# A change to a kernel

A Trainium2 kernel in raw Bass. Each change is traced through the code before it is run; then its result is given, and at the end why.

## The inputs

From the reference program:

~~~python
D_MODEL = 1024
BATCH = 1
SEQ = 512
DEPTH = 2
HEAD_DIM = 64
N_GROUPS = 4
GROUP_WIDTH = D_MODEL // N_GROUPS
D_MIX = N_GROUPS * GROUP_WIDTH
A_Q_HEADS = GROUP_WIDTH // HEAD_DIM
A_KV_HEADS = 2
D_Q_HEADS = GROUP_WIDTH // HEAD_DIM
D_KV_HEADS = 2
B_HEADS = GROUP_WIDTH // HEAD_DIM
C_HEADS = GROUP_WIDTH // HEAD_DIM
CONV_WIDTH = 3
WINDOW = 128
BLOCK = 128
GRID_W = 64
AXIS_DIM = HEAD_DIM // 2
ROPE_THETA = 10000.0
D_FF = 4 * D_MODEL
LN_EPS = 1e-5
RMS_EPS = 1e-6
DN_ALPHA = (2 * DEPTH) ** 0.25
DN_BETA = (8 * DEPTH) ** -0.25
NEG_INF = -1e30
SPLIT_SIZES = (
    A_Q_HEADS * HEAD_DIM, A_KV_HEADS * HEAD_DIM, A_KV_HEADS * HEAD_DIM,
    GROUP_WIDTH, GROUP_WIDTH, GROUP_WIDTH,
    GROUP_WIDTH,
    D_Q_HEADS * HEAD_DIM, D_KV_HEADS * HEAD_DIM, D_KV_HEADS * HEAD_DIM,
)
D_IN_PROJ = 2048
kernel_name = 'hymba_style_hybrid_encoder'
_drawn_inputs = setup_inputs
def setup_inputs(seed: int = 0) -> dict:
    key = jax.random.key(seed)
    ks = jax.random.split(key, 16)
    f32 = jnp.float32
    nrm = lambda k, shape: jax.random.normal(k, shape, dtype=f32)
    return {
        'x': nrm(ks[0], (BATCH, SEQ, D_MODEL)),
        'ln_in_g': 1.0 + 0.02 * nrm(ks[1], (D_MODEL,)),
        'ln_in_b': 0.02 * nrm(ks[2], (D_MODEL,)),
        'w_in': nrm(ks[3], (DEPTH, D_MODEL, D_IN_PROJ)) * D_MODEL ** -0.5,
        'conv_w': nrm(ks[4], (DEPTH, CONV_WIDTH, GROUP_WIDTH)) * CONV_WIDTH ** -0.5,
        'sink': 0.5 * nrm(ks[5], (DEPTH, A_Q_HEADS)),
        'qn_g': 1.0 + 0.02 * nrm(ks[6], (DEPTH, HEAD_DIM)),
        'kn_g': 1.0 + 0.02 * nrm(ks[7], (DEPTH, HEAD_DIM)),
        'grp_g': 1.0 + 0.02 * nrm(ks[8], (DEPTH, D_MIX)),
        'w_out': nrm(ks[9], (DEPTH, D_MIX, D_MODEL)) * (D_MIX ** -0.5) * DN_BETA,
        'ln1_g': 1.0 + 0.02 * nrm(ks[10], (DEPTH, D_MODEL)),
        'ln1_b': 0.02 * nrm(ks[11], (DEPTH, D_MODEL)),
        'w1': nrm(ks[12], (DEPTH, D_MODEL, D_FF)) * (D_MODEL ** -0.5) * DN_BETA,
        'w2': nrm(ks[13], (DEPTH, D_FF, D_MODEL)) * (D_FF ** -0.5) * DN_BETA,
        'ln2_g': 1.0 + 0.02 * nrm(ks[14], (DEPTH, D_MODEL)),
        'ln2_b': 0.02 * nrm(ks[15], (DEPTH, D_MODEL)),
    }
def setup_inputs(seed=0):
    import zlib
    import numpy as np
    out = dict(_drawn_inputs(seed))
    spreads = {}
    factors = {'sink': 8.0, 'qn_g': 8.0, 'kn_g': 8.0, 'grp_g': 5.751}
    for name, (base, spread) in spreads.items():
        noise = np.random.default_rng([zlib.crc32(name.encode()), seed]).standard_normal(out[name].shape)
        drawn = base * np.exp(spread * noise) if base else spread * noise
        out[name] = __import__('jax').numpy.asarray(drawn.astype(out[name].dtype))
    for name, factor in factors.items():
        out[name] = (out[name] * factor).astype(out[name].dtype)
    return out
~~~

## The kernel

This version passes the check below. Parts that the changes do not touch are left out, as marked.

~~~python
import math
from contextlib import ExitStack
import numpy as np
import concourse.bass as bass
from concourse import mybir
F32 = mybir.dt.float32
F32R = mybir.dt.float32r
ALU = mybir.AluOpType
ACT = mybir.ActivationFunctionType
AX_X = mybir.AxisListType.X
P = 128
D_MODEL = 1024
SEQ = 512
DEPTH = 2
HEAD_DIM = 64
GROUP = 256
# ... lines 17 to 26 left out
KT = D_MODEL // P
BANK = 512
BLOCK = 2048
RAW = 2
RING = 4
# ... lines 32 to 51 left out
QK = GROUP + P
QK_HEADS = QK // HEAD_DIM
UNITS = 32
# ... lines 55 to 57 left out
PER_LAYER = dict(
# ... lines 59 to 63 left out
    rope_cos=TOK, rope_sin=2 * TOK, qk_roped=2 * TOK, tk_copied=2 * TOK, aq_hi=4, aq_lo=4, bu_copied=2,
    conv_step=8, conv_out=2, group_square=4, square_added=2, square_sum=2,
# ... lines 66 to 72 stand in the diff
    return 2 * kv + j
def gain_column(b, j):
    return COL_GRP + 2 + j if b == IN_BLOCKS + 1 else COL_HEADS + 2 * (b - IN_BLOCKS - 2) + j
def unit(u):
    qb, j, kv = (u % 16) // 4, (u // 2) % 2, u % 2
    if u >= 16:
        return True, j, kv, qb, 0, TOK
    return False, j, kv, qb, max(0, qb - 1), min(TOK, qb + 2)
STAGES = 4
PAIRS = UNITS // 2
EARLY = 3
def pair(p):
# ... lines 85 to 92 stand in the diff
for _g in range(3):
    SIDE_STEPS.update({4 * _g + _t: w_items(_g, _t, _t + 1) for _t in range(TOK)})
# ... lines 95 to 100 left out
def sides_of(step):
    return range(FIRST_OF[step], FIRST_OF[step] + len(SIDE_STEPS[step])) if step in SIDE_STEPS else ()
# ... lines 103 to 108 left out
def build(nc, x_in, w_in, cols_in, rows_in, qk_gain_in, rope_in, dist_in, dft_in, head_dft_in, ident_first_in, out):
    ctx = ExitStack()
    with ctx:
        sems = {}
# ... lines 113 to 117 left out
        def place(name, shape, dt=F32, at=None):
            size = 4 * math.prod(shape[1:])
            offset = top[0] if at is None else at
            t = nc.alloc_sbuf_tensor_at(name, list(shape), dt, offset=offset)
            if at is None:
                top[0] += (size + 31) // 32 * 32
                assert top[0] <= nc.sbuf_usable_end, (name, top[0])
            return t, offset
        x, _ = place("x", [P, TOK, D_MODEL])
        h_hi, at_hi = place("h_hi", [P, KT, SEQ], F32R)
        h_lo, at_lo = place("h_lo", [P, KT, SEQ], F32R)
        mix_hi, _ = place("mix_hi", [P, KT, SEQ], F32R, at=at_hi)
        mix_lo, _ = place("mix_lo", [P, KT, SEQ], F32R, at=at_lo)
        w_raw, _ = place("w_raw", [P, RAW, BLOCK])
        w_hi, _ = place("w_hi", [P, RING, BLOCK], F32R)
        w_lo, _ = place("w_lo", [P, RING, BLOCK], F32R)
        hid_hi, at_hid = place("hid_hi", [P, HALF_KT, 7, HALF_TOK], F32R)
        hid_lo, _ = place("hid_lo", [P, HALF_KT, 7, HALF_TOK], F32R)
# ... lines 136 to 142 left out
        tk = share("tk", [P, TOK, GROUP + P])
        qkr = share("qkr", [P, TOK, QK])
        dv = share("dv", [P, TOK, P])
        dq_odd = share("dq_odd", [P, 2, SEQ], F32R)
        ak_twice, _ = place("ak_twice", [P, TOK, GROUP], at=rest[0])
        dq = share("dq", [P, 2, SEQ])
        dq_lo, _ = place("dq_lo", [P, 2, SEQ], F32R, at=rest[0] - 4 * 2 * SEQ)
        dk_twice, _ = place("dk_twice", [P, TOK, GROUP], at=rest[0])
        dk_lo = share("dk_lo", [P, 2, SEQ], F32R)
        pT = share("pT", [P, 2, BANK])
        y, at_y = place("y", [P, 2, SEQ])
        at_bz = rest[0] + 4 * (STAGES - 1) * BANK
        bz, _ = place("bz", [P, 2, SEQ], F32, at=at_bz)
        stage = share("stage", [P, STAGES, BANK])
        rest[0] = at_bz + 4 * 2 * SEQ
        head_out, _ = place("head_out", [P, 2, GROUP], F32, at=at_bz + 4 * SEQ)
        at_bo = rest[0]
        bo = share("bo", [P, 2, SEQ])
        dq_even, _ = place("dq_even", [P, 2, SEQ], F32R, at=at_bo)
        dk_hi, _ = place("dk_hi", [P, 2, SEQ], F32R, at=at_hid + 4 * TOK * (GROUP + P))
        co, _ = place("co", [P, 2, SEQ], F32, at=at_lo + 4 * 4 * SEQ)
        ak_hi, _ = place("ak_hi", [P, 2, SEQ], F32R, at=at_hi + 4 * 6 * SEQ)
        ak_lo, _ = place("ak_lo", [P, 2, SEQ], F32R, at=at_lo + 4 * 6 * SEQ)
        sqg, _ = place("sqg", [P, 2, SEQ], F32, at=at_y)
        at_sqd = rest[0]
        sqd = share("sqd", [P, 2, QK])
        rope_a = share("rope_a", [P, QK])
# ... lines 170 to 175 stand in the diff
        hid_sum, _ = place("hid_sum", [P, 4, HALF_TOK], F32, at=at_rows)
        qk_gain, _ = place("qk_gain", [P, QK])
        cols, _ = place("cols", [P, N_COLS])
        folded = share("folded", [P, TOK, GROUP])
        dist = share("dist", [P, 3 * P])
        dft, _ = place("dft", [P, TOK // 2, SEQ], F32, at=at_third)
        rope, _ = place("rope", [P, 2, TOK, HEAD_DIM], F32, at=at_third + 4 * (TOK // 2) * SEQ)
        head_dft, _ = place("head_dft", [P, 2, P], F32, at=at_third + 4 * ((TOK // 2) * SEQ + 2 * TOK * HEAD_DIM))
        ident_first, _ = place("ident_first", [P, P + 2 * KT])
        ident, first = ident_first[:, 0:P], ident_first[:, P:P + 2 * KT]
        ones, _ = place("ones", [P, 1])
        half_neg, _ = place("half_neg", [P, TOK * QK_HEADS])
        bn, _ = place("bn", [P, TOK, 2, 6])
        moments, _ = place("moments", [P, TOK, 2])
        row_sum, _ = place("row_sum", [P, 5])
        neg_mean, _ = place("neg_mean", [P, 5])
        row_square, _ = place("row_square", [P, 5])
        var_eps, _ = place("var_eps", [P, TOK])
        rstd, _ = place("rstd", [P, TOK])
        qk_ss, _ = place("qk_ss", [P, TOK, QK_HEADS])
        qk_r, _ = place("qk_r", [P, TOK, QK_HEADS])
        mean_sq, _ = place("mean_sq", [P, 4, TOK])
        group_r, _ = place("group_r", [P, 4, TOK])
        mx, _ = place("mx", [P, 2])
        neg_mx, _ = place("neg_mx", [P, 2])
        p_sum, _ = place("p_sum", [P, 2, 4])
# ... lines 202 to 208 stand in the diff
        w_half_landed = [sem(f"w_half_landed{b}") for b in range(RAW)]
        first_kept = sem("first_kept")
# ... lines 211 to 223 left out
        def twice(heads):
            return heads.rearrange("p (h d) -> p h d", h=2).unsqueeze(2).to_broadcast([P, 2, 2, HEAD_DIM])
        def at_(l, name, n):
            return l * PER_LAYER[name] + n
        def wait(eng, l, name, n):
            eng.wait_ge(sems[name], at_(l, name, n))
        def turn_bank(which, t, half):
            return bank[2 * t + half if which else 4 + half]
        def first_row(which, half):
            return bank[(2, 6)[which] + half]
# ... lines 234 to 241 stand in the diff
            return l * PER_LAYER["w_lo"] + c * CHUNK_OPERANDS + (MLP0 + i)
        def raw_of(i):
# ... lines 244 to 248 left out
        def _(sp):
            def load_weights(b, half):
                c = slice(half * BLOCK // 2, (half + 1) * BLOCK // 2)
# ... lines 252 to 254 left out
            for n in range(2):
                c = slice(n * BANK, (n + 1) * BANK)
# ... lines 257 to 325 left out
        def _(pe):
# ... lines 327 to 370 left out
            for l in range(DEPTH):
# ... lines 372 to 388 left out
                def weights_low(t, kts):
                    for kt in kts:
# ... lines 391 to 393 left out
                        done = pe.matmul(dst, t_hi, m_lo, start=False, stop=kt == KT - 1)
# ... lines 395 to 466 left out
                def scores(u):
                    in_d, j, kv, qb, k0, k1 = unit(u)
# ... lines 469 to 474 left out
                    if u >= 2:
                        wait(pe, l, "probs", u - 1)
# ... lines 477 to 480 left out
                    pe.matmul(dst, both, (dk_lo if in_d else ak_lo)[:, kv, k], start=False, stop=True).then_inc(sems["scores"], 1)
# ... lines 482 to 497 left out
                def side(k):
# ... lines 499 to 502 left out
                    else:
                        before = SIDE[k - 2][0]
                        if before == "s":
                            wait(pe, l, "square_mean", kind_before(k - 2, "s") + 1)
# ... lines 507 to 514 left out
                    elif item[0] == "w":
# ... lines 516 to 518 left out
                        if g == 0:
                            wait(pe, l, "mix_lo", 2)
                        elif g == 1:
                            wait(pe, l, "fourier_lo", 2)
                        else:
                            wait(pe, l, "mix_lo", 2 + 4 * (g - 2) + t + 1)
                        for j in range(2):
                            c = 2 * g + j
                            last = three(b[:], mix_hi[:, c, t * P:(t + 1) * P], mix_lo[:, c, t * P:(t + 1) * P],
                                         *w_cols(IN_BLOCKS + g, j, D_MODEL, n * BANK, BANK), j == 0, j == 1)
                        last.then_inc(sems["products"], 1)
                def turn_stream(t):
                    name, n = {1: ("prob_copied", UNITS), 2: ("mix_lo", 10), 3: ("added", 32)}[t]
# ... lines 532 to 534 left out
                for ct in range(2):
                    wait(pe, l, "freq_copied", ct + 1)
                    done = 0
                    for which, n, at in ((0, HALF // 2 + 1, 0), (1, HALF // 2 - 1, HALF + 1), (0, HALF // 2, 1), (1, HALF // 2, HALF)):
                        last = pe.matmul(bank[4 + ct][:, at:at + 2 * n - 1:2], head_dft[:, which, :],
                                         freq[:, ct, done:done + n], start=True, stop=True)
# ... lines 541 to 552 stand in the diff
                    if u >= 2:
                        wait(pe, l, "prob_copied", u - 1)
# ... lines 555 to 600 stand in the diff
                def hidden(m, kt, t0, t1, first, last):
                    s_hi, s_lo = w_cols(m // 2, kt, 2 * P, (m % 2) * P, P)
                    c = slice(t0 * P, t1 * P)
# ... lines 604 to 612 left out
                def half_product(a, b, dst, t, kt, first):
                    q = slice(t * P, (t + 1) * P)
# ... lines 615 to 619 left out
                    done = pe.matmul(bank[dst + t][:], s_lo, m_hi, start=False, stop=stop, skip_group_check=goes_on)
                    if kt == HALF_KT - 1:
                        done.then_inc(sems["products"], 1)
# ... lines 623 to 680 left out
        def _(act):
            act.dma_start(ident_first[:], ident_first_in).then_inc(ident_landed, 16)
            def split_part(l, b, part, raw=None):
                c = slice(part * PART, (part + 1) * PART)
                done = act.copy(w_hi[:, b % RING, c], (w_raw[:, b % RAW, :] if raw is None else raw)[:, c])
# ... lines 686 to 697 left out
            def stream_high(l, which, t, half):
                wait(act, l, "turned", 8 * which + 2 * t + half + 1)
                src, dst = turned_half(which, t, half)
# ... lines 701 to 738 left out
            with act.Fori(0, DEPTH) as l:
# ... lines 740 to 752 left out
                for t in range(TOK):
                    wait(act, l, "products", 4 + t + 1)
                    act.copy(tk[:, t, :], bank[4 + t][:, 0:GROUP + P]).then_inc(sems["tk_copied"], 1)
                    act.copy(ak_twice[:, t, :].rearrange("p (h c d) -> p h c d", h=2, c=2),
                             twice(bank[4 + t][:, GROUP + P:BANK])).then_inc(sems["tk_copied"], 1)
                split(l, 6, 8)
                split(l, 7, 8)
                for j in range(2):
                    wait(act, l, "products", 8 + j + 1)
                    for kv in range(2):
                        own = slice(kv * HEAD_DIM, (kv + 1) * HEAD_DIM)
                        act.activation(aq[own, kv, j, :], bank[j][own, :], ACT.Copy, scale=HEAD_DIM ** -0.5).then_inc(sems["aq_hi"], 1)
                split(l, 8, 10)
                for j in range(2):
                    wait(act, l, "products", 10 + j + 1)
                    act.copy(bz[:, j, :], bank[2 + j][:]).then_inc(sems["bu_copied"], 1)
# ... lines 769 to 772 left out
                def square(j, src):
                    act.activation(sqg[:, j, :], src, ACT.Square).then_inc(sems["group_square"], 1)
                def mix_high(g, j, src):
                    c = 2 * g + j
                    act.activation(mix_hi[:, c, :], src, ACT.Copy, scale=cols[:, COL_GRP + c:COL_GRP + c + 1]).then_inc(sems["mix_hi"], 1)
                def exponents(u):
                    in_d, j, kv, qb, k0, k1 = unit(u)
# ... lines 780 to 783 left out
                    if in_d:
                        wait(act, l, "prob_turned", u - STAGES + 1)
                        act.activation(stage[:, u % STAGES, 0:n], bank[u % 2][:, 0:n], ACT.Exp, bias=bias,
                                       scale=HEAD_DIM ** -0.5, accum_out=p_sum[:, quad, i:i + 1]).then_inc(sems["probs"], 1)
                    else:
# ... lines 789 to 791 left out
                        act.activation(stage[:, u % STAGES, 0:n], stage[:, u % STAGES, 0:n], ACT.Exp, bias=bias,
                                       accum_out=p_sum[:, quad, i:i + 1]).then_inc(sems["probs"], 1)
                wait(act, l, "conv_out", 1)
                square(0, bo[:, 0, :])
                for kv in range(2):
                    wait(act, l, "qk_turned", kv + 1)
                    act.copy(ak_hi[:, kv, :], bank[2 + kv][:]).then_inc(sems["k_hi"], 1)
                wait(act, l, "conv_out", 2)
                square(1, bo[:, 1, :])
                for j in range(2):
                    wait(act, l, "qk_turned", 2 + j + 1)
                    act.copy(dq[:, j, :], bank[j][:]).then_inc(sems["dq_copied"], 1)
                def copy_frequencies(ct):
                    wait(act, l, "freq", ct + 1)
                    wait(act, l, "qk_roped", 2 * TOK)
                    act.copy(freq[:, ct, :], bank[4 + ct][:]).then_inc(sems["freq_copied"], 1)
# ... lines 808 to 814 left out
                for kv in range(2):
                    act.copy(dk_hi[:, kv, :], bank[6 + kv][:]).then_inc(sems["k_hi"], 1)
                exponents(1)
# ... lines 818 to 832 stand in the diff
                        act.wait_ge(w_landed[b % RAW], l * (16 * LANDED[b % RAW]) + 16 * (b // RAW + 1))
                        wait(act, l, "products", released)
                    c = slice(half * BLOCK // 2, (half + 1) * BLOCK // 2)
                    done = act.copy(w_hi[:, b % RING, c], w_raw[:, b % RAW, c])
                    if half == 1:
                        done.then_inc(sems["w_hi"], 1)
                def copy_turned(u):
                    _, _, _, _, k0, k1 = unit(u)
                    wait(act, l, "prob_turned", u + 1)
                    if u >= 2:
                        wait(act, l, "attended", u - 1)
                    act.copy(pT[:, u % 2, 0:(k1 - k0) * P], bank[2 + u % 2][:, 0:(k1 - k0) * P]).then_inc(sems["prob_copied"], 1)
                def stream_high_tile(t):
# ... lines 846 to 853 stand in the diff
                    if p in (0, 1):
                        wait(act, l, "fourier_out", p + 1)
# ... lines 856 to 863 stand in the diff
                        j = p // 2 - 1
                        wait(act, l, "mix_lo", 2)
                        wait(act, l, "dq_copied", j + 1)
                        act.copy(dq_even[:, j, :], dq[:, j, :]).then_inc(sems["dq_hi"], 1)
                        act.copy(dq_odd[:, j, :], dq[:, j, :]).then_inc(sems["dq_hi"], 1)
# ... lines 869 to 871 left out
                        split_half(12, p - 6, 24)
# ... lines 873 to 881 stand in the diff
                    if i:
                        wait(act, l, "row_square", i)
                    wait(act, l, "added", n_added)
                    act.activation(junk, x[:, t, :], ACT.Copy, accum_out=row_sum[:, i:i + 1]).then_inc(sems["row_sum"], 1)
                    wait(act, l, "row_sum", i + 1)
                    act.activation(neg_mean[:, i:i + 1], row_sum[:, i:i + 1], ACT.Copy, scale=-1.0 / D_MODEL).then_inc(sems["neg_mean"], 1)
# ... lines 888 to 895 stand in the diff
                stream_high_tile(2)
                stream_high_tile(3)
                def chunk(c, last):
                    def squared(m):
# ... lines 900 to 908 left out
                        act.activation(y[:, m % 2, :], y[:, m % 2, :], ACT.Square).then_inc(sems["hidden_square"], 1)
                        act.wait_ge(sems["hidden_square"], l * 32 + c * KT + (m + 1))
                    def first_quarter(i):
                        act.copy(hid_hi[:, i, A11, :], y[:, 0, 0:HALF_TOK]).then_inc(sems["hidden_hi"], 1)
                    def other_quarters(i):
                        act.copy(hid_hi[:, i, A12:A22 + 1, :], y[:, 1, :].rearrange("p (a n) -> p a n", a=2)).then_inc(sems["hidden_hi"], 1)
                    def sums(i):
                        act.wait_ge(sems["hidden_sum"], l * (16 * CHUNKS) + c * 16 + 4 * (i + 1))
                        act.copy(hid_hi[:, i, S1:S4 + 1, :], hid_sum[:]).then_inc(sems["hidden_hi"], 1)
# ... lines 918 to 942 left out
                def spread_rows(which):
                    for half in range(2):
                        c = slice(which * D_MODEL + half * BANK, which * D_MODEL + (half + 1) * BANK)
                        act.copy(bank[2 * which + half][:], rows[:, c]).then_inc(rows_spread, 1)
                with act.If(l > DEPTH - 2):
                    act.wait_ge(sems["rows"], 16 * 2 * DEPTH)
# ... lines 949 to 974 left out
        def _(dve):
# ... lines 976 to 1063 left out
            def low_half(l, which, t, half):
                wait(dve, l, "h_hi", 8 * which + 2 * t + half + 1)
                src, dst = turned_half(which, t, half)
# ... lines 1067 to 1110 left out
            with dve.Fori(0, DEPTH) as l:
# ... lines 1112 to 1133 left out
                for t in range(TOK):
# ... lines 1135 to 1138 left out
                    dve.tensor_tensor(rope_a[:].rearrange("p (h d) -> p h d", h=QK_HEADS), heads,
                                      rope[:, 0:1, t, :].to_broadcast([P, QK_HEADS, HEAD_DIM]), ALU.mult).then_inc(sems["rope_cos"], 1)
# ... lines 1141 to 1143 left out
                    for f in range(2):
                        sines = rope[:, 1, t, :].rearrange("p (a f m) -> p a f m", a=2, f=2)[:, :, f, :]
                        for_heads = sines.unsqueeze(1).to_broadcast([P, QK_HEADS, 2, m])
                        src = quarters[:, :, 1 - f, :].rearrange("p (h a) m -> p h a m", a=2)
                        dst = turned[:, :, f, :].rearrange("p (h a) m -> p h a m", a=2)
                        dve.tensor_tensor(dst, src, for_heads, ALU.mult).then_inc(sems["rope_sin"], 1)
                    wait(dve, l, "rope_cos", t + 1)
                    wait(dve, l, "rope_sin", 2 * t + 2)
                    dve.tensor_tensor(qkr[:, t, 0:GROUP], rope_a[:, 0:GROUP], rope_b[:, 0:GROUP], ALU.add).then_inc(sems["qk_roped"], 1)
                    dve.tensor_tensor(dk_twice[:, t, :].rearrange("p (h c d) -> p h c d", h=2, c=2),
                                      twice(rope_a[:, GROUP:QK]), twice(rope_b[:, GROUP:QK]), ALU.add).then_inc(sems["qk_roped"], 1)
# ... lines 1155 to 1170 left out
                for j in range(2):
# ... lines 1172 to 1175 left out
                    dve.tensor_tensor(z, bank[4 + j][:], z, ALU.mult).then_inc(sems["conv_step"], 1)
                    wait(dve, l, "conv_step", 4 * j + 1)
                    dve.tensor_scalar(o, z, tap[1], None, ALU.mult).then_inc(sems["conv_step"], 1)
                    wait(dve, l, "conv_step", 4 * j + 2)
                    dve.scalar_tensor_tensor(out=o[:, 1:SEQ], in0=z[:, 0:SEQ - 1], scalar=tap[0], in1=o[:, 1:SEQ],
                                             op0=ALU.mult, op1=ALU.add).then_inc(sems["conv_step"], 1)
                    wait(dve, l, "conv_step", 4 * j + 3)
                    dve.scalar_tensor_tensor(out=o[:, 0:SEQ - 1], in0=z[:, 1:SEQ], scalar=tap[2], in1=o[:, 0:SEQ - 1],
                                             op0=ALU.mult, op1=ALU.add).then_inc(sems["conv_step"], 1)
                split_gained_half(l, 10, 0)
                split_gained_half(l, 10, 1)
                for j in range(2):
                    wait(dve, l, "products", 14 + j + 1)
                    wait(dve, l, "conv_step", 4 * j + 4)
                    dve.tensor_tensor(bo[:, j, :], bank[6 + j][:], bo[:, j, :], ALU.mult).then_inc(sems["conv_out"], 1)
                for kv in range(2):
                    wait(dve, l, "k_hi", kv + 1)
                    dve.tensor_tensor(ak_lo[:, kv, :], bank[2 + kv][:], ak_hi[:, kv, :].bitcast(F32), ALU.subtract)\
                       .then_inc(sems["k_lo"], 1)
                def mix_low(g, j, src):
                    c = 2 * g + j
                    wait(dve, l, "mix_hi", c + 1)
                    dve.scalar_tensor_tensor(out=mix_lo[:, c, :], in0=src, scalar=cols[:, COL_GRP + c:COL_GRP + c + 1],
# ... lines 1199 to 1228 stand in the diff
                    n = (k1 - k0) * P
                    sl = slice(u % 2, u % 2 + 1)
                    wait(dve, l, "scores", u + 1)
                    if u >= 2:
                        wait(dve, l, "probs", u - 1)
                    if not in_d:
                        head = head_of(j, kv)
                        if u >= STAGES:
                            wait(dve, l, "prob_turned", u - STAGES + 1)
                        d0 = (k0 - qb + 1) * P
                        dve.scalar_tensor_tensor(out=stage[:, u % STAGES, 0:n], in0=dist[:, d0:d0 + n], scalar=2.0 ** (-8.0 * (head + 1) / A_HEADS),
                                                 in1=bank[u % 2][:, 0:n], op0=ALU.mult, op1=ALU.add).then_inc(sems["biased"], 1)
# ... lines 1241 to 1243 left out
                        dve.tensor_scalar(neg_mx[:, sl], mx[:, sl], cols[:, COL_SINK + head:COL_SINK + head + 1], -1.0,
                                          ALU.max, ALU.mult).then_inc(sems["neg_max"], 1)
                    else:
                        dve.reduce_max(mx[:, sl], bank[u % 2][:, 0:n], AX_X).then_inc(sems["row_max"], 1)
                        wait(dve, l, "row_max", u + 1)
                        dve.tensor_scalar(neg_mx[:, sl], mx[:, sl], -HEAD_DIM ** -0.5, None, ALU.mult).then_inc(sems["neg_max"], 1)
# ... lines 1250 to 1253 left out
                def side(k):
# ... lines 1255 to 1260 left out
                    elif item[0] == "w":
# ... lines 1262 to 1268 left out
                        dve.scalar_tensor_tensor(out=xs, in0=b[:], scalar=group_r[:, g, t:t + 1], in1=xs, op0=ALU.mult, op1=ALU.add)\
# ... lines 1270 to 1276 left out
                for kv in range(2):
                    wait(dve, l, "k_hi", 2 + kv + 1)
                    dve.tensor_tensor(dk_lo[:, kv, :], bank[6 + kv][:], dk_hi[:, kv, :].bitcast(F32), ALU.subtract)\
                       .then_inc(sems["k_lo"], 1)
                side(0)
                for ct in range(2):
                    wait(dve, l, "sine_copied", ct + 1)
                    cosine, o = bank[4 + ct], co[:, ct, :]
                    dve.tensor_tensor(o[:, 1:HALF - 1], cosine[:, 1:HALF - 1], sine[:, ct, :], ALU.subtract).then_inc(sems["fourier_step"], 1)
# ... lines 1286 to 1291 stand in the diff
                        if u % 2 == 0:
                            for k in sides_of(p):
                                if SIDE[k][0] == "s":
                                    side(k)
# ... lines 1296 to 1317 stand in the diff
                k = 2 * l + 1
                variance_of_squares(l, 0, 2)
# ... lines 1320 to 1327 left out
                def chunk(c, last):
# ... lines 1329 to 1336 left out
                    def other_quarters(i):
# ... lines 1338 to 1350 left out
                        dve.tensor_tensor(hid_lo[:, i, A12:A22 + 1, :], y[:, 1, :].rearrange("p (a n) -> p a n", a=2),
                                          hid_hi[:, i, A12:A22 + 1, :].bitcast(F32), ALU.subtract).then_inc(sems["hidden_lo"], 1)
                        hidden_high(3 * i + 3)
                        dve.tensor_tensor(hid_lo[:, i, S1:S4 + 1, :], hid_sum[:], hid_hi[:, i, S1:S4 + 1, :].bitcast(F32),
                                          ALU.subtract).then_inc(sems["hidden_lo"], 1)
                    def add(n):
# ... lines 1357 to 1360 left out
                        dve.wait_ge(sems["added"], l * PER_LAYER["added"] + c * CHUNK_ADDS + (32 if before is None else 32 + before + t + 1))
# ... lines 1362 to 1459 left out
        def _(pool):
            def load_params(l):
                pool.dma_start(cols[:], cols_in[bass.ds(l, 1)].rearrange("a p n -> p (a n)")).then_inc(sems["param"], 16)
                pool.dma_start(qk_gain[:], qk_gain_in[bass.ds(l, 1)].to_broadcast([P, QK])).then_inc(sems["param"], 16)
            def load_rows(k):
                pool.wait_ge(sems["normed"], 8 * k)
                pool.dma_start(rows[:], rows_in[bass.ds(k - 1, 1)].to_broadcast([P, 2 * D_MODEL])).then_inc(sems["rows"], 16)
# ... lines 1467 to 1472 left out
            def split_low(l, b):
                wait(pool, l, "w_hi", b + 1)
                pool.tensor_tensor(w_lo[:, b % RING, :], w_raw[:, b % RAW, :], w_hi[:, b % RING, :].bitcast(F32),
                                   ALU.subtract).then_inc(sems["w_lo"], 1)
            def split_low_part(l, b, part):
# ... lines 1478 to 1482 left out
                c = slice(part * PART, (part + 1) * PART)
                pool.tensor_tensor(w_lo[:, b % RING, c], w_raw[:, b % RAW, c], w_hi[:, b % RING, c].bitcast(F32),
                                   ALU.subtract).then_inc(sems["w_lo" if last else "w_lo_part"], 1)
# ... lines 1486 to 1495 left out
            split_low_part(0, 1, 2)
            split_low_part(0, 1, 3)
            load_params(0)
            layer_norm_rstd(0, 3)
            with pool.Fori(0, DEPTH) as l:
                wait(pool, l, "qk_eps", TOK)
                power(qk_r[:].rearrange("p t h -> p (t h)"), qk_ss[:].rearrange("p t h -> p (t h)"), TOK * QK_HEADS)\
                    .then_inc(sems["qk_rstd"], 1)
                for g in range(2):
                    wait(pool, l, "group_square", 2 * g + 2)
                    pool.tensor_tensor(sqg[:, 0, :], sqg[:, 0, :], sqg[:, 1, :], ALU.add).then_inc(sems["square_added"], 1)
                    if g == 1:
                        for j in range(2):
                            wait(pool, l, "mix_hi", 2 + j + 1)
                            pool.tensor_tensor(mix_lo[:, 2 + j, :], co[:, j, :], mix_hi[:, 2 + j, :].bitcast(F32), ALU.subtract)\
# ... lines 1511 to 1516 stand in the diff
                        layer_norm_rstd(2 * l + 1, q - 5, q - 4)
                    if q == 0:
                        for j in range(2):
# ... lines 1520 to 1525 stand in the diff
                        pool.dma_start(dq_even[HEAD_DIM:P, :, :], dq_lo[0:HEAD_DIM, :, :]).then_inc(sems["dq_moved"], 16)
                        pool.dma_start(dq_odd[0:HEAD_DIM, :, :], dq_lo[HEAD_DIM:P, :, :]).then_inc(sems["dq_moved"], 16)
                    if q == 2:
                        wait(pool, l, "w_lo", 12)
# ... lines 1530 to 1534 left out
                layer_norm_rstd(2 * l + 1, 2)
                load_params(l + 1)
                wait(pool, l, "hidden_lo", 12 * CHUNKS)
                load_rows(2 * l + 2)
                with pool.If(l < DEPTH - 1):
                    layer_norm_rstd(2 * l + 2)
            pool.wait_ge(sems["rows"], 16 * 2 * DEPTH)
            def add_offset(t, half):
                pool.wait_ge(last_scaled, 2 * t + half + 1)
                c = slice(half * BANK, (half + 1) * BANK)
                pool.tensor_tensor(x[:, t, c], x[:, t, c], rows[:, D_MODEL + half * BANK:D_MODEL + (half + 1) * BANK],
                                   ALU.add).then_inc(last_normed, 1)
            layer_norm_rstd(2 * DEPTH, 0, 2)
# ... lines 1548 to 1550 left out
            layer_norm_rstd(2 * DEPTH, 2, 3)
            add_offset(2, 0)
            add_offset(2, 1)
            layer_norm_rstd(2 * DEPTH, 3)
# ... lines 1555 to 1636 left out
~~~

## The check

Each version is built for the chip and then run in the instruction-level simulator with its race detector on. The run must end, and the outputs must be finite and agree with the reference within bounds. A version can fail by a data race, a semaphore race, a deadlock, NaN or inf, wrong values, a read of memory that it has not written, or a refusal by the build. The simulator fills memory that was never written with NaN and refuses most reads of bytes that still belong to an earlier tile. The race detector takes semaphore waits and drains, with what follows from them, as order. Queue order serves between TensorE's matmuls and transposes, except in the row-tile case below; on another engine it does not order a compute instruction's write after an earlier compute instruction's read, whatever the distance. It also counts as data races, when nothing orders them, two engines on one PSUM bank and 32-partition quadrant, reads included; two matmuls from different row tiles of one tiling mode into one bank and quadrant; and two Pool instructions in which different Q7 cores both read or both write the same 16 partitions, the cores being counted from each operand's start partition. A wait on an engine's compute instruction covers its earlier compute instructions. Most reads of SBUF or PSUM bytes last written under another tensor's name are refused, padding included.

## Change 1, to the kernel above

~~~diff
--- before.py
+++ after.py
@@ -66,7 +66,7 @@
     mix_hi=12, mix_lo=10, fourier_lo=2, square_mean=10, group_rstd=10,
     qk_turned=6, k_hi=4, k_lo=4, dq_copied=2, dq_hi=4, dq_lo=2, dq_moved=32, freq=2, freq_copied=2, mixed=2, sine_copied=2, folded=2, fourier_step=4, fourier_out=2,
     scores=UNITS, biased=16, row_max=UNITS, neg_max=UNITS, sink_exp=16, probs=UNITS, denom=4,
-    inv_denom=8, head_out=8, out_square=8, mix_turned=8, prob_turned=UNITS, prob_copied=UNITS, attended=UNITS,
+    inv_denom=8, inv_widened=8, inv_turned=8, inv_copied=8, head_out=8, out_square=8, out_square_added=8, quad_sum=8, prob_turned=UNITS, prob_copied=UNITS, attended=UNITS,
     added=4 * 8 + CHUNKS * CHUNK_ADDS, relu=32, hidden_square=32, hidden_sum=16 * CHUNKS, hidden_hi=12 * CHUNKS, hidden_lo=12 * CHUNKS,
 )
 def head_of(j, kv):
@@ -85,8 +85,12 @@
     return [u for u in (2 * p, 2 * p + 1) if 0 <= u < UNITS]
 def quad_scaled_in(step):
     return (step - 3) // 2 if step >= 3 and step % 2 else None
-def quad_turned_in(step):
+def quad_inverted_in(step):
+    return quad_scaled_in(step + 1)
+def quad_high_in(step):
     return quad_scaled_in(step - 1)
+def quad_mean_in(step):
+    return quad_scaled_in(step - 2)
 def w_items(g, t0=0, t1=TOK):
     return [("w", g, t, n) for t in range(t0, t1) for n in range(2)]
 SIDE_STEPS = {-1: [("s", 0)]}
@@ -170,6 +174,8 @@
         rope_b = share("rope_b", [P, QK])
         freq, _ = place("freq", [P, 2, BANK], F32, at=at_sqd)
         head_square, _ = place("head_square", [P, GROUP], F32, at=at_sqd)
+        inv_rows, _ = place("inv_rows", [P, GROUP], F32, at=at_sqd + 4 * GROUP)
+        inv_wide, _ = place("inv_wide", [P, GROUP], F32, at=at_sqd + 4 * 2 * GROUP)
         sine, _ = place("sine", [P, 2, SEQ - HALF], F32, at=at_sqd + 4 * 2 * BANK)
         rows, at_rows = place("rows", [P, 2 * D_MODEL])
         aq, _ = place("aq", [P, 2, 2, SEQ], F32R, at=at_rows)
@@ -202,7 +208,6 @@
         sink_e, _ = place("sink_e", [P, 2, 4])
         den, _ = place("den", [P, 2, 4])
         inv, _ = place("inv", [P, 2, 4])
-        head_ss, _ = place("head_ss", [P, 2])
         bank = [ctx.enter_context(nc.psum_tensor(f"bank{i}", [P, BANK], F32)) for i in range(8)]
         x_landed = [sem(f"x_landed{t}") for t in range(TOK)]
         x_half_landed = [sem(f"x_half_landed{n}") for n in range(2)]
@@ -234,8 +239,8 @@
         def turned_half(which, t, half):
             place_in_h = (slice(None), slice(4 * half, 4 * half + 4), slice(t * P, (t + 1) * P))
             return turn_bank(which, t, half)[:].rearrange("p (c n) -> p c n", c=4), place_in_h
-        def turned_quad(q):
-            src = bank[4 + q % 2][:, GROUP:].rearrange("p (c n) -> p c n", c=2)
+        def quad_out(q):
+            src = head_out[:, q % 2, :].rearrange("p (c n) -> p c n", c=2)
             g, t = 2 + q // 4, q % 4
             return src, (slice(None), slice(2 * g, 2 * g + 2), slice(t * P, (t + 1) * P))
         def operand(l, c, i):
@@ -541,12 +546,15 @@
                         done += n
                     last.then_inc(sems["mixed"], 1)
                 side(0)
-                def turn_quad(q):
-                    wait(pe, l, "head_out", q + 1)
+                def turn_inverse(q):
+                    wait(pe, l, "inv_widened", q + 1)
                     for j in range(2):
-                        last = pe.transpose(bank[4 + q % 2][:, GROUP + j * P:GROUP + (j + 1) * P],
-                                            head_out[:, q % 2, j * P:(j + 1) * P], ident)
-                    last.then_inc(sems["mix_turned"], 1)
+                        last = pe.transpose(bank[4 + q % 2][:, GROUP + j * P:GROUP + (j + 1) * P], inv_wide[:, j * P:(j + 1) * P], ident)
+                    last.then_inc(sems["inv_turned"], 1)
+                def sum_quad(q):
+                    wait(pe, l, "out_square_added", q + 1)
+                    pe.matmul(bank[4 + q % 2][:, GROUP:GROUP + 1], head_square[:, 0:P], ones[:], start=True, stop=True)\
+                      .then_inc(sems["quad_sum"], 1)
                 def turn_probs(u):
                     _, _, _, _, k0, k1 = unit(u)
                     wait(pe, l, "probs", u + 1)
@@ -555,46 +563,48 @@
                     for i in range(k1 - k0):
                         last = pe.transpose(bank[2 + u % 2][:, i * P:(i + 1) * P], stage[:, u % STAGES, i * P:(i + 1) * P], ident)
                     last.then_inc(sems["prob_turned"], 1)
-                def take_values(u):
-                    in_d, j, kv, qb, k0, k1 = unit(u)
-                    wait(pe, l, "prob_copied", u + 1)
-                    if u == 0:
+                def take_values(p):
+                    in_d, j, _, _, k0, k1 = unit(2 * p)
+                    wait(pe, l, "prob_copied", 2 * p + 2)
+                    if p == 0:
                         wait(pe, l, "fourier_out", 2)
-                    if u % 4 == 0 and u >= 8:
-                        wait(pe, l, "mix_lo", 2 + u // 4 - 1)
-                    c = (2 * j + kv) * HEAD_DIM
+                    if p % 2 == 0 and p >= 4:
+                        wait(pe, l, "square_mean", 2 + p // 2 - 1)
                     for i in range(k1 - k0):
-                        v = dv[:, k0 + i, kv * HEAD_DIM:(kv + 1) * HEAD_DIM] if in_d else \
-                            tk[:, k0 + i, 2 * P + kv * HEAD_DIM:2 * P + (kv + 1) * HEAD_DIM]
-                        last = pe.matmul(bank[4 + (u // 4) % 2][:, c:c + HEAD_DIM], pT[:, u % 2, i * P:(i + 1) * P], v,
-                                         start=(i == 0), stop=(i == k1 - k0 - 1))
-                    last.then_inc(sems["attended"], 1)
+                        for kv in range(2):
+                            d = slice(kv * HEAD_DIM, (kv + 1) * HEAD_DIM)
+                            v = dv[:, k0 + i, d] if in_d else tk[:, k0 + i, 2 * P + kv * HEAD_DIM:2 * P + (kv + 1) * HEAD_DIM]
+                            done = pe.matmul(bank[4 + (p // 2) % 2][d, j * P:(j + 1) * P], v, pT[:, kv, i * P:(i + 1) * P],
+                                             start=(i == 0), stop=(i == k1 - k0 - 1))
+                            if i == k1 - k0 - 1:
+                                done.then_inc(sems["attended"], 1)
                 for p in range(PAIRS):
                     for u in pair(p):
                         if u >= 2:
                             scores(u)
                     for k in sides_of(p):
                         side(k)
-                    for u in pair(p - 2):
-                        take_values(u)
-                    if quad_turned_in(p) is not None:
-                        turn_quad(quad_turned_in(p))
+                    if p >= 2:
+                        take_values(p - 2)
+                    if quad_scaled_in(p) is not None:
+                        turn_inverse(quad_scaled_in(p))
+                    if quad_high_in(p) is not None:
+                        sum_quad(quad_high_in(p))
                     for u in pair(p - 1):
                         turn_probs(u)
                 wait(pe, l, "probs", UNITS)
                 turn_half(l, 1, 0, 0)
-                for u in pair(PAIRS - 2):
-                    take_values(u)
+                take_values(PAIRS - 2)
                 for u in pair(PAIRS - 1):
                     turn_probs(u)
-                turn_quad(6)
+                sum_quad(6)
                 turn_half(l, 1, 0, 1)
-                for u in pair(PAIRS - 1):
-                    take_values(u)
+                take_values(PAIRS - 1)
+                turn_inverse(7)
                 last_sides = list(sides_of(PAIRS))
                 side(last_sides[0])
-                turn_quad(7)
                 side(last_sides[1])
+                sum_quad(7)
                 turn_stream(1)
                 side(last_sides[2])
                 side(last_sides[3])
@@ -818,15 +828,18 @@
                 for ct in range(2):
                     wait(act, l, "mixed", ct + 1)
                     act.copy(sine[:, ct, :], bank[4 + ct][:, HALF:SEQ]).then_inc(sems["sine_copied"], 1)
+                def copy_inverse(q):
+                    wait(act, l, "inv_turned", q + 1)
+                    if q >= 1:
+                        wait(act, l, "head_out", q)
+                    act.copy(inv_rows[:], bank[4 + q % 2][:, GROUP:]).then_inc(sems["inv_copied"], 1)
                 def square_head_out(q):
                     wait(act, l, "head_out", q + 1)
                     if q >= 1:
-                        wait(act, l, "out_square", q)
-                    act.activation(head_square[:], head_out[:, q % 2, :], ACT.Square,
-                                   accum_out=head_ss[:, q % 2:q % 2 + 1]).then_inc(sems["out_square"], 1)
+                        wait(act, l, "quad_sum", q)
+                    act.activation(head_square[:], head_out[:, q % 2, :], ACT.Square).then_inc(sems["out_square"], 1)
                 def mix_high_quad(q):
-                    wait(act, l, "mix_turned", q + 1)
-                    src, dst = turned_quad(q)
+                    src, dst = quad_out(q)
                     act.copy(mix_hi[dst], src).then_inc(sems["mix_hi"], 1)
                 def split_half(b, half, released):
                     if half == 0:
@@ -846,8 +859,8 @@
                     stream_high(l, 1, t, 0)
                     stream_high(l, 1, t, 1)
                 for p in range(PAIRS):
-                    if quad_turned_in(p) is not None:
-                        square_head_out(quad_turned_in(p))
+                    if quad_high_in(p) is not None:
+                        square_head_out(quad_high_in(p))
                     for u in pair(p):
                         if u >= 2:
                             exponents(u)
@@ -856,8 +869,10 @@
                         wait(act, l, "square_sum", 1)
                         square(p, co[:, p, :])
                         act.copy(mix_hi[:, 2 + p, :], co[:, p, :]).then_inc(sems["mix_hi"], 1)
-                    if quad_turned_in(p) is not None:
-                        mix_high_quad(quad_turned_in(p))
+                    if quad_high_in(p) is not None:
+                        mix_high_quad(quad_high_in(p))
+                    if quad_scaled_in(p) is not None:
+                        copy_inverse(quad_scaled_in(p))
                     for u in pair(p - 1):
                         copy_turned(u)
                     if p in (2, 4):
@@ -873,9 +888,10 @@
                     if p in (9, 10):
                         split_half(13, p - 9, 32)
                 square_head_out(6)
+                mix_high_quad(6)
                 for u in pair(PAIRS - 1):
                     copy_turned(u)
-                mix_high_quad(6)
+                copy_inverse(7)
                 stream_high_tile(0)
                 def row_moments(i, t, n_added):
                     junk = y[:].rearrange("p a n -> p (a n)")
@@ -888,8 +904,9 @@
                     wait(act, l, "neg_mean", i + 1)
                     act.activation(junk, x[:, t, :], ACT.Square, bias=neg_mean[:, i:i + 1], accum_out=row_square[:, i:i + 1])\
                        .then_inc(sems["row_square"], 1)
+                wait(act, l, "head_out", 8)
+                mix_high_quad(7)
                 square_head_out(7)
-                mix_high_quad(7)
                 stream_high_tile(1)
                 row_moments(0, 2, 30)
                 row_moments(1, 3, 32)
@@ -1199,30 +1216,33 @@
                                              in1=mix_hi[:, c, :].bitcast(F32), op0=ALU.mult, op1=ALU.subtract).then_inc(sems["mix_lo"], 1)
                 def mean_square(dst, src, done):
                     dve.tensor_scalar(dst, src, ALPHA ** 2 / GROUP, ALPHA ** 2 * RMS_EPS, ALU.mult, ALU.add).then_inc(sems["square_mean"], 1)
-                def scale_quad(q):
+                def invert_quad(q):
                     b = q % 2
-                    wait(dve, l, "attended", 4 * q + 4)
+                    wait(dve, l, "probs", 4 * q + 4)
+                    if q >= 2:
+                        wait(dve, l, "inv_widened", q - 1)
                     total = p_sum[:, b, :]
                     if q < 4:
                         dve.tensor_tensor(den[:, b, :], p_sum[:, b, :], sink_e[:, b, :], ALU.add).then_inc(sems["denom"], 1)
                         wait(dve, l, "denom", q + 1)
                         total = den[:, b, :]
                     dve.reciprocal(inv[:, b, :], total).then_inc(sems["inv_denom"], 1)
-                    wait(dve, l, "inv_denom", q + 1)
+                def scale_quad(q):
+                    b = q % 2
+                    wait(dve, l, "attended", 4 * q + 4)
+                    wait(dve, l, "inv_copied", q + 1)
                     if q >= 2:
                         wait(dve, l, "out_square", q - 1)
-                        wait(dve, l, "mix_turned", q - 1)
-                    dve.tensor_tensor(head_out[:, b, :].rearrange("p (h d) -> p h d", h=4),
-                                      bank[4 + b][:, 0:GROUP].rearrange("p (h d) -> p h d", h=4),
-                                      inv[:, b, :].unsqueeze(2).to_broadcast([P, 4, HEAD_DIM]), ALU.mult).then_inc(sems["head_out"], 1)
+                    dve.tensor_tensor(head_out[:, b, :], bank[4 + b][:, 0:GROUP], inv_rows[:], ALU.mult).then_inc(sems["head_out"], 1)
+                def mean_quad(q):
+                    g, t = 2 + q // 4, q % 4
+                    wait(dve, l, "quad_sum", q + 1)
+                    mean_square(mean_sq[:, g, t:t + 1], bank[4 + q % 2][:, GROUP:GROUP + 1], q)
                 def mix_low_quad(q):
-                    g, t = 2 + q // 4, q % 4
-                    wait(dve, l, "out_square", q + 1)
                     if q == 0:
                         wait(dve, l, "fourier_lo", 2)
-                    mean_square(mean_sq[:, g, t:t + 1], head_ss[:, q % 2:q % 2 + 1], q)
                     wait(dve, l, "mix_hi", 4 + q + 1)
-                    src, dst = turned_quad(q)
+                    src, dst = quad_out(q)
                     dve.tensor_tensor(mix_lo[dst], src, mix_hi[dst].bitcast(F32), ALU.subtract).then_inc(sems["mix_lo"], 1)
                 def row_maximum(u):
                     in_d, j, kv, qb, k0, k1 = unit(u)
@@ -1286,6 +1306,8 @@
                     dve.tensor_tensor(o[:, SEQ - 1:HALF - 1:-1], cosine[:, 1:HALF - 1], sine[:, ct, :], ALU.add).then_inc(sems["fourier_step"], 1)
                     dve.tensor_copy(o[:, 0:HALF:HALF - 1], cosine[:, 0:HALF:HALF - 1]).then_inc(sems["fourier_out"], 1)
                 for p in range(PAIRS):
+                    if quad_mean_in(p) is not None:
+                        mean_quad(quad_mean_in(p))
                     for u in pair(p):
                         if u >= 2:
                             row_maximum(u)
@@ -1296,22 +1318,27 @@
                     for k in sides_of(p):
                         if SIDE[k][0] == "w":
                             side(k)
-                    if quad_turned_in(p) is not None:
-                        mix_low_quad(quad_turned_in(p))
+                    if quad_high_in(p) is not None:
+                        mix_low_quad(quad_high_in(p))
+                    if quad_inverted_in(p) is not None:
+                        invert_quad(quad_inverted_in(p))
                     if quad_scaled_in(p) is not None:
                         scale_quad(quad_scaled_in(p))
                     if p in (4, 6):
                         split_gained_half(l, 11, (p - 4) // 2)
                     if p == 14:
                         normalise_first(l, 0)
+                invert_quad(7)
+                mix_low_quad(6)
                 normalise_first(l, 1)
-                mix_low_quad(6)
+                mean_quad(6)
                 scale_quad(7)
                 stream_low(l, 1, 0)
                 last_sides = list(sides_of(PAIRS))
                 side(last_sides[0])
                 mix_low_quad(7)
                 side(last_sides[1])
+                mean_quad(7)
                 stream_low(l, 1, 1)
                 side(last_sides[2])
                 side(last_sides[3])
@@ -1511,6 +1538,13 @@
                                 .then_inc(sems["fourier_lo"], 1)
                     wait(pool, l, "square_mean", g + 1)
                     power(group_r[:, g, :], mean_sq[:, g, :], TOK).then_inc(sems["group_rstd"], 1)
+                def widen_inverse(q):
+                    wait(pool, l, "inv_denom", q + 1)
+                    if q >= 1:
+                        wait(pool, l, "inv_turned", q)
+                    pool.tensor_copy(inv_wide[:].rearrange("p (h d) -> p h d", h=4),
+                                     inv[:, q % 2, :].unsqueeze(2).to_broadcast([P, 4, HEAD_DIM])).then_inc(sems["inv_widened"], 1)
+                widen_inverse(0)
                 for q in range(8):
                     g, t = q // 4, q % 4
                     if q in (5, 6):
@@ -1520,6 +1554,11 @@
                             wait(pool, l, "dq_hi", 2 * j + 2)
                             pool.tensor_tensor(dq_lo[:, j, :], dq[:, j, :], dq_even[:, j, :].bitcast(F32), ALU.subtract).then_inc(sems["dq_lo"], 1)
                         wait(pool, l, "dq_lo", 2)
+                    wait(pool, l, "out_square", q + 1)
+                    pool.tensor_tensor(head_square[:, 0:P], head_square[:, 0:P], head_square[:, P:GROUP], ALU.add)\
+                        .then_inc(sems["out_square_added"], 1)
+                    if q < 7:
+                        widen_inverse(q + 1)
                     wait(pool, l, "square_mean", 2 + q + 1)
                     power(group_r[:, 2 + g, t:t + 1], mean_sq[:, 2 + g, t:t + 1], 1).then_inc(sems["group_rstd"], 1)
                     if q == 0:
~~~

### Trace

1. The hunks, in order.
- `PER_LAYER`: `mix_turned` goes; `inv_widened`, `inv_turned`, `inv_copied`, `out_square_added`, `quad_sum` arrive, 8 each.
- Step functions: `quad_turned_in` becomes `quad_inverted_in`, `quad_high_in` and `quad_mean_in`.
- SBUF: `inv_rows` and `inv_wide` are placed at `at_sqd` plus 256 and 512 floats; `head_ss` goes.
- `quad_out` reads `head_out` in place of banks 4 and 5.
- PE: `turn_inverse`, `sum_quad`, and `take_values` per pair with transposed output in banks 4 and 5; new loop and tail order.
- ACT: `copy_inverse`; `square_head_out` without accumulator; moved `mix_high_quad`.
- DVE: `invert_quad`, `scale_quad`, `mean_quad`, `mix_low_quad` reordered.
- Pool: `widen_inverse`, and an in-place add on `head_square` after the `dq` block.

2. Step arithmetic. `quad_scaled_in` gives 3→0, 5→1, 15→6. `quad_inverted_in` gives 2→0, 14→6. `quad_high_in` gives 4→0, 6→1, 14→5. `quad_mean_in` gives 5→0, 15→5. Quads 6 and 7 finish in the tails, so each new semaphore receives its 8 increments.

3. Layout. Does the transposed product line up with the widened inverse? Pair p has j = p % 2 and quad p // 2. The output is partition 64·kv+d, column 128·j+query. `inv_wide` column 128·j+64·kv+d holds slot 2j+kv of the quad in `inv`, and its transpose, once copied to `inv_rows`, puts that value at the same partition and column. The operands match. `quad_out` maps c to j, as the old transposes did. `sum_quad` contracts 128 partitions of the folded squares, giving 256 features per query. The values are right.

4. Matmul legality and PSUM bits. `v` is [128, 64] and the rhs is [128, 128]. Outputs start at partition 0 or 64, so these are two column tiles over all rows. The kv groups interleave over i with `start=(i == 0)`. The Trainium skill's PSUM page says a first matmul clears bits per bank and per quadrant written, and that groups in different quadrants are independent. Groups j=0 and j=1 share quadrants, but j=0 has finished before j=1 starts. `turn_inverse` and `sum_quad` open no group inside another. This closes.

5. Bank collisions, quad q, bank 4+q%2. `copy_inverse` waits `inv_turned`; `scale_quad` waits `attended` 4q+4 and `inv_copied` q+1; `sum_quad` waits `out_square_added`, which follows `head_out`; `mean_quad` waits `quad_sum`. The next writer, `take_values(2q+4)`, waits `square_mean` 2+q+1, which is `mean_quad(q)`. That covers the earlier DVE and ACT reads. At the end, `turn_stream(2)` waits only `mix_lo` 10, while `mean_quad(7)` follows `mix_low_quad(7)`. Its transposes need the normalised tile 2, whose variance comes from `variance_of_squares`, later on DVE than `mean_quad(7)`. The waits inside `turn_half` are left out; the data flow suggests that order.

6. SBUF reuse. Is `head_out[b]` overwritten while DVE's own `mix_low_quad(q-2)` may still read it? Queue order does not serve there. `scale_quad(q)` waits `attended` 4q+4, and PE's `take_values(2q)` before that waited for `mean_quad(q-2)`, which DVE issues after `mix_low_quad(q-2)`. ACT's read in `mix_high_quad(q-2)` is covered because `mix_low_quad` waited `mix_hi`. `inv_rows` is guarded by `head_out` q, `inv_wide` by `inv_turned` q, `inv` by `inv_widened` q-1, and `head_square` by `quad_sum` q. All closed.

7. First writes over `freq`. `inv_rows` is floats 256..511 and `inv_wide` 512..767, both inside `freq`. PE's reads of `freq` precede `mixed` 2. ACT waits for `mixed` directly, and DVE waits `sine_copied` 2 before `invert_quad(0)`, whose `inv_denom` releases Pool. Every new name is written before its first read.

8. `sink_e` for `invert_quad`. It now waits `probs` 4q+4 instead of `attended`. The sink exponent's line is left out. If it stands within `exponents` before the final activation, which increments `probs`, the wait covers it.

9. Deadlock, walking step 4 on each engine. PE in step 4 runs `scores(8)`, `scores(9)`, the sides, `take_values(2)`, then, since `quad_high_in(4)` is 0, `sum_quad(0)`, and only after it `for u in pair(p - 1): turn_probs(u)`, meaning units 6 and 7. `sum_quad(0)` stands at `wait(pe, l, "out_square_added", q + 1)`, value 1.

10. Who supplies that 1? Pool's loop at q=0. Its order is `widen_inverse(0)`, then under `if q == 0` the `dq` block with `wait(pool, l, "dq_hi", 2 * j + 2)` for j=0 and j=1, then `wait(pool, l, "dq_lo", 2)`, then `wait(pool, l, "out_square", q + 1)` and the add. So the add needs `dq_hi` at 4.

11. Who supplies `dq_hi` 3 and 4? ACT, under `if p in (2, 4)` with `j = p // 2 - 1`: p=2 gives 1 and 2, p=4 gives 3 and 4. In ACT's step 4 that block follows `for u in pair(p - 1): copy_turned(u)`, which is `copy_turned(6)` and `copy_turned(7)`. `copy_turned(6)` waits `prob_turned` 7.

12. Who supplies `prob_turned` 7? PE's `turn_probs(6)`, in step 4, behind `sum_quad(0)`. The cycle is therefore: PE `sum_quad(0)` → Pool add → `dq_hi` 4 → ACT after `copy_turned(6)` → `prob_turned` 7 → PE `turn_probs(6)`, queued behind `sum_quad(0)`.

13. Can any link be met otherwise? Units 6 and 7 are turned only for p-1 = 3. `dq_hi` totals 4 per layer, and the two printed copies per j are its producers, so the count cannot arrive early. Pool reaches its first add only after both j trips. In the old code the Pool `dq` block blocked only `power` for quad 0, and PE had `turn_quad(0)` waiting on DVE's `head_out`, so no PE wait at step 4 passed through this Pool block. The cycle is new.

14. Does anything fail earlier? Up to step 4 the new work includes `invert_quad(0)`, `widen_inverse(0)`, `turn_inverse(0)`, `copy_inverse(0)`, `scale_quad(0)`, `square_head_out(0)`, `mix_high_quad(0)`. `widen_inverse(0)` precedes the `dq` block, so step 3 goes through; ACT in step 4 squares and copies quad 0 and stops at `copy_turned(6)`. Steps 5 to 7 showed these accesses ordered.

15. Weighing. The arithmetic, bank use and buffer reuse hold as far as the lines show. The wait cycle in steps 9 to 12 is met in layer 0 on every schedule, because each engine works through its own queue in order. The forecast is that PE, ACT and Pool stop for ever around step 4 of the attention loop, and DVE follows when its next wait is unmet.

Verdict before the run: it deadlocks (chance of passing: 3 in 100).

### Result

The version deadlocked.

~~~text
DeadlockException: Deadlock detected!
simulate(): machine quiescent with 11 timeline(s) still parked — deadlock:
  Core 0: PE waits for PL, PL waits for ACT, ACT waits for PE.
  The program has branches, so an instruction said to be still to come may never run.
  Core 0: PE is stuck at I-1346 (Matmult, kernel.py:556): out_square_added (Sem193) is 0 and must be >= 1. PL I-9026 (TensorTensor, kernel.py:1558) would add 1, but comes 3 instructions after I-9019, where PL is stuck; 7 more instructions would add to it.
  Core 0: PL is stuck at I-9019 (TensorTensor, kernel.py:1555): dq_hi (Sem170) is 2 and must be >= 4. ACT I-6137 (TensorCopy, kernel.py:882) adds 1 on each pass of its loop, and ACT is stuck in that loop at I-6178; 3 more instructions would add to it.
  Core 0: ACT is stuck at I-6178 (EventSemaphore, just before kernel.py:857): prob_turned (Sem195) is 6 and must be >= 7. PE I-1351 (Matmult, kernel.py:564) would add 1, but comes 4 instructions after I-1346, where PE is stuck; 57 more instructions would add to it.
  Core 0: DVE is stuck at I-7550 (TensorScalarPtr, kernel.py:1218): quad_sum (Sem194) is 0 and must be >= 1. PE I-1346 (Matmult, kernel.py:556) would add 1, but PE is stuck at it; 15 more instructions would add to it.
  Core 0: SP is stuck at I-9250 (FusedRegOps, just befo
~~~

## Trying a fix

Steps 9 to 12 found it: `out_square_added` is 0, `dq_hi` 2 of 4, `prob_turned` 6 of 7, and DVE's `quad_sum` 0 follows. Pool's add must precede its `dq_hi` waits; moving that block beside its DMAs keeps PE's order.

~~~diff
--- before.py
+++ after.py
@@ -1550,9 +1550,4 @@
                     if q in (5, 6):
                         layer_norm_rstd(2 * l + 1, q - 5, q - 4)
-                    if q == 0:
-                        for j in range(2):
-                            wait(pool, l, "dq_hi", 2 * j + 2)
-                            pool.tensor_tensor(dq_lo[:, j, :], dq[:, j, :], dq_even[:, j, :].bitcast(F32), ALU.subtract).then_inc(sems["dq_lo"], 1)
-                        wait(pool, l, "dq_lo", 2)
                     wait(pool, l, "out_square", q + 1)
                     pool.tensor_tensor(head_square[:, 0:P], head_square[:, 0:P], head_square[:, P:GROUP], ALU.add)\
@@ -1563,4 +1558,8 @@
                     power(group_r[:, 2 + g, t:t + 1], mean_sq[:, 2 + g, t:t + 1], 1).then_inc(sems["group_rstd"], 1)
                     if q == 0:
+                        for j in range(2):
+                            wait(pool, l, "dq_hi", 2 * j + 2)
+                            pool.tensor_tensor(dq_lo[:, j, :], dq[:, j, :], dq_even[:, j, :].bitcast(F32), ALU.subtract).then_inc(sems["dq_lo"], 1)
+                        wait(pool, l, "dq_lo", 2)
                         pool.dma_start(dq_even[HEAD_DIM:P, :, :], dq_lo[0:HEAD_DIM, :, :]).then_inc(sems["dq_moved"], 16)
                         pool.dma_start(dq_odd[0:HEAD_DIM, :, :], dq_lo[HEAD_DIM:P, :, :]).then_inc(sems["dq_moved"], 16)
~~~

Pool now adds for quad 0 once `out_square` is 1, so `sum_quad(0)` releases `turn_probs(6)`, and ACT reaches the last `dq_hi` copies. `widen_inverse(1)` and `mean_quad(0)` need nothing from the moved block, and the DMAs still precede unit 16's scores. Counts and space are unchanged. The remaining risk is a hidden fault later on: the left-out variance steps before Pool's adds for quads 5 and 6, or a bank race in the tail. A pass is likely. Chance of passing: 82 in 100.

The patched version passed the check.

The pass bears out the cycle and the forecast; the patched version was not run on a chip. The patch cures the fault and keeps the whole change. "Pool's add must precede its `dq_hi` waits" is too strong: with PE's and ACT's order kept, only the wait for 4 had to follow it, since `dq_hi` 2 comes at p=2. The j=0 subtraction gives up its place ahead of quad 0's add and `power`. The forecast's variance risk rested on left-out lines, and so does its claim that the DMAs precede unit 16's scores: no printed line of PE waits for `dq_moved`.

## Why change 1 failed

The deciding rule comes from code and message: each engine stops at its first unmet wait, so a producer inherits every wait queued ahead of it. Before the change, PE's step 4 held `turn_quad(0)`, waiting on DVE's `head_out`, and nothing PE needed there came from Pool behind the `dq` block. The Trainium skill's hang page lists an unsatisfiable set of semaphore waits as a cause, so a chip would hang too (not run).

The trace in hindsight. Steps 9 to 12 decided it, and they hold. Step 15's "DVE follows" matches DVE stuck at `mean_quad(0)`, the first work of its step 5. Step 13's "blocked only `power` for quad 0" is too narrow: the `dq` DMAs and all later Pool work stood behind that block too. Its conclusion holds, since no PE wait in step 4 needed that work.

Step 8 rested on the left-out sink exponent, and step 5 on the left-out waits of `turn_half`. The patched version keeps those lines and passed, which settles both doubts for this check but not for the chip. The trace named no second fault, and the run of the patched version showed none.

To carry over. When a new hand-off is inserted into an engine's in-order stream, list every wait that its producer makes or stands behind in its own queue, and trace each back to its source; if one source needs work that the new consumer holds up on its own engine, as `turn_probs(6)` behind `sum_quad(0)`, the engines deadlock.
